# A change to a kernel

A Trainium2 kernel in raw Bass. Each change is traced through the code before it is run; then its result is given, and at the end why.

## The inputs

From the reference program:

~~~python
D_MODEL = 2048
BATCH = 1
SEQ = 256
DEPTH = 1
MIX_WIDTH = D_MODEL
DIFF_WIDTH = MIX_WIDTH // 2
MLA_WIDTH = MIX_WIDTH - DIFF_WIDTH
DH_DIFF = 64
DV_DIFF = 2 * DH_DIFF
H_DIFF = DIFF_WIDTH // DV_DIFF
QK_NOPE = 128
QK_ROPE = 64
QK_HEAD = QK_NOPE + QK_ROPE
V_MLA = 128
H_MLA = MLA_WIDTH // V_MLA
Q_LORA = 512
KV_LORA = 256
ROPE_THETA = 10000.0
D_FF = ((8 * D_MODEL + 3 * 256 - 1) // (3 * 256)) * 256
REL_BUCKETS = 32
REL_MAX_DIST = 128
Q_BLOCK = 128
EPS = 1e-6
Q_DIFF_COLS = H_DIFF * 2 * DH_DIFF
K_DIFF_COLS = H_DIFF * 2 * DH_DIFF
V_DIFF_COLS = H_DIFF * DV_DIFF
IN_COLS = Q_DIFF_COLS + K_DIFF_COLS + V_DIFF_COLS + Q_LORA + KV_LORA + QK_ROPE
N_MEM = 256
BRANCH_W = 1024
N_BRANCH = 3
CHUNK = 128
SG_GROUPS = 8
SG_GROUP_W = BRANCH_W // SG_GROUPS
SSM_GROUP_W = 16
SSM_GROUPS = BRANCH_W // SSM_GROUP_W
SSM_STATE = 64
XA_HEADS = 4
XA_HEAD_DIM = BRANCH_W // XA_HEADS
N_IN = 7 * BRANCH_W + N_BRANCH * D_MODEL
DT_MIN = 1e-3
DT_MAX = 1e-1
EIG_CLIP = 1e-4
def setup_inputs(seed=0):
    out = dict(first_inputs(seed))
    for name, value in second_inputs(seed + 1).items():
        if name != "x":
            out[name + "_2"] = value
    return out
def setup_inputs(seed=0):
    import zlib
    import numpy as np
    out = dict(_drawn_inputs(seed))
    spreads = {}
    factors = {'g_norm1': 8.0,
     'g_q_diff': 8.0,
     'g_k_diff': 8.0,
     'lambda_vecs': 8.0,
     'g_subln': 23.774,
     'g_q_a': 8.0,
     'g_kv_a': 8.0,
     'g_q_mla': 8.0,
     'g_k_mla': 8.0,
     'g_norm2': 7.068,
     'mem_norm_g_2': 41.711,
     'sg_ln_g_2': 42.456,
     'sg_ln_b_2': 64.0,
     'ssm_a_re_2': 64.0,
     'ssm_a_im_2': 26.352,
     'ssm_log_dt_2': 27.616,
     'ssm_b_re_2': 35.032,
     'ssm_b_im_2': 37.008,
     'ssm_c_re_2': 36.416,
     'ssm_c_im_2': 37.72,
     'glu_w_2': 27.0,
     'glu_b_2': 64.0,
     'pre_norm_g_2': 4.963,
     'post_norm_g_2': 8.0,
     'sg_w_2': 2.723,
     'sg_b_2': 8.0,
     'ssm_d_2': 8.0}
    for name, (base, spread) in spreads.items():
        noise = np.random.default_rng([zlib.crc32(name.encode()), seed]).standard_normal(out[name].shape)
        drawn = base * np.exp(spread * noise) if base else spread * noise
        out[name] = __import__('jax').numpy.asarray(drawn.astype(out[name].dtype))
    for name, factor in factors.items():
        out[name] = (out[name] * factor).astype(out[name].dtype)
    return out
~~~

## The kernel

This version passes the check below. Parts that the changes do not touch are left out, as marked.

~~~python
from contextlib import ExitStack, contextmanager
import numpy as np
import concourse.bass as bass
from concourse import mybir
F32 = mybir.dt.float32
F32R = mybir.dt.float32r
ALU = mybir.AluOpType
ACT = mybir.ActivationFunctionType
AXX = mybir.AxisListType.X
P = 128
SEQ = 256
TT = SEQ // P
D = 2048
KD = D // P
W = 512
# ... lines 16 to 19 left out
BW = 1024
IN2 = 7 * BW + 3 * D
SLOTS = 4
RING = 4
AW = 2 * W
LAMBDA_INIT = 0.2
# ... lines 26 to 40 left out
SMALL_DMAS = 8
S0 = "gggg"
# ... lines 43 to 46 left out
IN_ORDER = (6, 7, 0, 1, 2, 3, 4, 5)
G8 = "gggggggg"
B2 = "bbg" * 8
B7 = "gbgbgbgbgbgbgbg"
N0 = "gbgbgbgbgbgbgg"
D_EVEN = "gbgbgbgbgbgbgbgb"
D_FIRST = "ggggggggbbbbbbbb"
D_LATE = "ggggbbgbbgbbgbbg"
RING_AGAIN = (8, 9)
BY_RING = 7
QUARTERS = 4
TAU = 64
# ... lines 59 to 65 stand in the diff
          "a0", "a1", "a2", "a3", "read2", "x0", "x1", "x2", "x3", "read3", "y00", "y01", "y10", "y11", "b0", "b1", "b2", "b3",
          "m0", "m1", "m2", "m3", "m4", "m5", "m6", "m7"])
TILE = {name: k for k, name in enumerate(TILES)}
# ... lines 69 to 71 left out
class Place:
    SERIES = ("raw", "ring", "fold", "unit", "block", "chunk", "ada", "head", "norm", "tanh", "high", "link")
    def __init__(self, engine, name, link):
        self.engine, self.name, self.sem = engine, name, link
        self.n = dict.fromkeys(self.SERIES, 0)
        self.i, self.per = None, {}
    def at(self, series, ahead=0):
        v = self.n[series] + ahead
        return v if self.i is None or not self.per.get(series) else self.i * self.per[series] + v
    def step(self, series, k=1):
        self.n[series] += k
    def slot(self, series, slots):
        assert self.i is None or self.per.get(series, 0) % slots == 0
        return self.n[series] % slots
    def behind(self, start, u):
        return start + u - self.n["unit"]
    def landed(self):
        v = 16 * (self.n["raw"] // SLOTS + 1)
        return v if self.i is None else self.i * (16 * self.per["raw"] // SLOTS) + v
    def link(self, ins):
        ins.then_inc(self.sem, 1)
        self.step("link")
        self.engine.wait_ge(self.sem, self.at("link"))
    @contextmanager
    def loop(self, key, count, **per):
        if self.sem is not None:
            per["link"] = LINKS.get((self.name, key), 0)
        before = dict(self.n)
# ... lines 100 to 108 left out
def build(nc, t, out):
    ctx = ExitStack()
    with ctx:
        def sb(name, shape, dt=F32, stack=ctx):
            return stack.enter_context(nc.sbuf_tensor(name, shape, dt))
        def sem(name):
            return ctx.enter_context(nc.semaphore(name))
        sb("front", [P, 96])
        raw = sb("raw", [P, SLOTS, 2, W])
        w_hi = sb("w_hi", [P, SLOTS, 2, W], F32R)
        w_lo = sb("w_lo", [P, SLOTS, 2, W], F32R)
        x_hi = sb("x_hi", [P, KD, SEQ], F32R)
        x_lo = sb("x_lo", [P, KD, SEQ], F32R)
        kv_mem = sb("kv_mem", [P, 4096])
        mem_kT = kv_mem[:, 0:2048].rearrange("p (k t) -> p k t", t=SEQ)
        mem_v = kv_mem[:, 2048:4096].rearrange("p (a n) -> p a n", a=TT)
# ... lines 125 to 127 left out
        ident = sb("ident", [P, P])
# ... lines 129 to 133 left out
        mod_cols = sb("mod_cols", [P, 4, KD])
        comb = sb("comb", [P, 3, KD])
# ... lines 136 to 138 left out
        stats = sb("stats", [P, 12, TT])
        head_stats = sb("head_stats", [P, 64])
        lam = sb("lam", [P, 8])
# ... lines 142 to 152 left out
        def col(name, k=0, n=1):
            at = ROWS[name][0] + k
            return cols[:, at:at + n]
        with ExitStack() as ph:
# ... lines 157 to 164 stand in the diff
            lv_rows = sb("lv_rows", [P, 4, 64], stack=ph)
            rb_rows = sb("rb_rows", [32, HD], stack=ph)
            rb_wide = sb("rb_wide", [32, P], stack=ph)
            onehot = sb("onehot", [32, W], stack=ph)
            rb_line = sb("rb_line", [P, W], stack=ph)
# ... lines 170 to 234 left out
        wide_c = [prep[:, (4 + k) * BW:(5 + k) * BW] for k in range(2)]
        sgw = prep[:, BW:2 * BW].rearrange("p (g n) -> p g n", n=P)
# ... lines 237 to 239 left out
        psum = ctx.enter_context(nc.psum_tensor("psum", [P, 8, W], F32))
        line_dram = nc.dram_tensor("rel_line", (HD, P, W), F32, kind="Internal").ap()
        x1_dram = nc.dram_tensor("x1_kept", (P, TT * D), F32, kind="Internal").ap()
# ... lines 243 to 248 stand in the diff
        tile_free = [sem("tile0_free"), sem("tile1_free")]
        chunks_turned, chunks_high, chunks_taken = sem("chunks_turned"), sem("chunks_high"), sem("chunks_taken")
        ada_summed, ada_taken = sem("ada_summed"), sem("ada_taken")
        norm_asked, norm_given = sem("norm_asked"), sem("norm_given")
# ... lines 253 to 255 left out
        rows_in, mem_in, x_in, small_in, gate_b_in = (sem(n) for n in ("rows_in", "mem_in", "x_in", "small_in", "gate_b_in"))
        consts_set, c_tanh = sem("consts_set"), sem("c_tanh")
        mem_scaled, x_scaled, comb_set = sem("mem_scaled"), sem("x_scaled"), sem("comb_set")
        line_summed, line_set, line_out, bias_in = (sem(n) for n in ("line_summed", "line_set", "line_out", "bias_in"))
        heads_spread = sem("heads_spread")
        lam_dots, lam_exp = sem("lam_dots"), sem("lam_exp")
# ... lines 262 to 276 left out
        y_summed, y_squared, y_poly, y_tanh, y_set = (sem("y_" + n) for n in ("summed", "squared", "poly", "tanh", "set"))
# ... lines 278 to 282 left out
        def tok_view(x):
            return x.rearrange("(a p) n -> p a n", p=P)
        def pair(p):
            return psum[:, 2 * p:2 * p + 2, :]
        block = ctx.enter_context(nc.Block())
        @block.sync
        def _(sp):
            pl = Place(sp, "sp", None)
            views = {n: rows_view(t[n]) for n in (
                "w_ada", "w_in", "w_q_b", "w_kv_b", "w_out", "w_gate", "w_up", "w_down", "xa_wk", "xa_wv",
                "w_in_2", "glu_w", "w_branch", "w_out_2")}
            def walk(name, k, c, width=W):
# ... lines 295 to 300 stand in the diff
                    if kind == "b":
                        s = pl.slot("ring", RING)
                        sp.wait_ge(ring_used, pl.at("ring", 1))
                        sp.dma_start(ring[:, s, :], views["w_ada"][:, k, c:c + AW]).then_inc(ring_landed[s], 16)
                        pl.step("ring")
# ... lines 306 to 312 stand in the diff
                        pl.step("fold")
                    else:
                        name, k, c, width = next(src)
                        sp.dma_start(raw[:, s, :, 0:width], views[name][:, k:k + 2, bass.ds(c, width)]).then_inc(landed[s], 16)
                    pl.step("raw")
            def first_weights():
                for name, c in (("xa_wk", 0), ("xa_wv", 0), ("xa_wk", W), ("xa_wv", W)):
                    for k in range(0, KD, 2):
                        yield name, k, c, W
                for b in IN_ORDER:
# ... lines 323 to 333 stand in the diff
            load(A4)
            for b in range(3):
                load(C_Q[b], walk("w_q_b", 0, b * W, W))
            for b in range(4):
                load("g", walk("w_kv_b", 0, b * W, W))
            load(A8)
            for b in range(4):
                if b == 0:
                    load(D_FIRST[:8], walk("w_out", 0, 0, W))
                    sp.wait_ge(head_done, 2 + 16)
# ... lines 344 to 375 left out
            with pl.loop("w_out_2", 2, raw=16) as i:
                load(S0 + S0, walk("w_out_2", 0, i * 2 * W, W))
                load(S0 + S0, walk("w_out_2", 0, i * 2 * W + W, W))
            for a in range(TT):
                for h in range(2):
                    sp.wait_ge(out_set, 2 * a + h + 1)
                    sp.dma_start(tok_view(out)[:, a, h * BW:(h + 1) * BW], out_t[:, a, h * BW:(h + 1) * BW]).then_inc(stored, 16)
            sp.wait_ge(stored, 16 * 2 * TT)
        @block.tensor
# ... lines 385 to 391 stand in the diff
            pe.sem_inc(chunks_taken, 2)
            pe.sem_inc(ada_taken, 1)
            pe.sem_inc(head_done, 2)
            pe.sem_inc(tanh_used, 1)
            def turn(srcs, rows=P):
                bank = 4 + pl.slot("chunk", 2)
                pe.wait_ge(chunks_taken, pl.at("chunk", 1))
                for j, src in enumerate(srcs):
                    r = src.shape[0]
                    last = pe.transpose(psum[0:src.shape[1], bank, j * P:j * P + r], src, ident[0:r, 0:r])
                last.then_inc(chunks_turned, 1)
                pl.step("chunk")
            def turn_all(x, tiles):
                for k in range(0, tiles, 2):
                    turn([x[:, a, (k + j) * P:(k + j + 1) * P] for j in range(2) for a in range(TT)])
            def operand_ready():
                pe.wait_ge(chunks_taken, pl.at("chunk", 2))
            def banks_free():
                operand_ready()
                pe.wait_ge(pair_taken[0], (pl.n["block"] + 1) // 2 + 1)
                pe.wait_ge(pair_taken[1], pl.n["block"] // 2 + 1)
            state = {}
            def begin(hi, lo, tile, units, width=W):
                state.update(hi=hi, lo=lo, tile=tile, u=0, units=units, width=width)
            def multiply(seg):
                for kind in seg:
                    if kind != "g":
                        pl.step("fold")
                        pl.step("ring" if kind == "b" else "raw")
                        continue
                    pl.step("raw")
                    b, u, units, width = pl.slot("block", 2), state["u"], state["units"], state["width"]
                    if u == 0:
                        pe.wait_ge(pair_taken[b], pl.at("block", 0) // 2 + 1 if pl.i is None else taken_value(b))
                    pe.wait_ge(raw_used, pl.at("raw", SLOTS))
                    s = pl.slot("unit", SLOTS)
                    for a in range(TT):
                        for kk in range(2):
                            k = state["tile"] + 2 * u + kk
                            cut = slice(a * P, (a + 1) * P)
                            for n, (x, w) in enumerate(((state["hi"], w_hi), (state["lo"], w_hi), (state["hi"], w_lo))):
                                last = pe.matmul(pair(b)[:, a, 0:width], x[:, k, cut], w[:, s, kk, 0:width],
                                                 start=(u == 0 and kk == 0 and n == 0),
                                                 stop=(u == units - 1 and kk == 1 and n == 2))
                    last.then_inc(units_multiplied, 1)
                    pl.step("unit")
                    state["u"] += 1
                    if state["u"] == units:
                        pl.step("block")
            def taken_value(b):
                return pl.i * (pl.per["block"] // 2) + (pl.n["block"] // 2 + 1)
            def sum_ada():
                g = pl.n["ada"]
                if g < BY_RING:
                    pe.wait_ge(ring_used, RING + KD * (g + 1))
                elif g in RING_AGAIN:
                    pe.wait_ge(ring_used, RING + KD * (g + 1 - RING_AGAIN[0] + BY_RING))
                else:
                    pe.wait_ge(raw_used, pl.at("raw", SLOTS))
                pe.wait_ge(ada_taken, pl.at("ada", 1))
                at = sums_of(g)
                if g // 2 in (2, 5):
                    for j in range(2):
                        last = pe.matmul(psum[:, 6 + j, :], ones[:, :], at[:, j * W:(j + 1) * W], start=True, stop=True)
                else:
                    for j in range(8):
# ... lines 458 to 480 stand in the diff
                for u in range(8):
# ... lines 482 to 510 stand in the diff
                pe.wait_ge(chunks_taken, pl.at("chunk", 1))
                for j, k in enumerate((18, 8, 13, 20, 21)):
                    last = pe.transpose(psum[:, bank, j * 32:(j + 1) * 32], sm[:, k, :], ident[0:32, 0:32])
                last.then_inc(chunks_turned, 1)
                pl.step("chunk")
# ... lines 516 to 519 left out
            for n in range(1, 8):
                begin(x_hi, x_lo, 0, 8, in_width(IN_ORDER[n]))
                seg = B7 if n < 7 else G8
# ... lines 523 to 538 left out
            def turn_first():
                pe.wait_ge(ada_taken, pl.at("ada", 1))
                pe.wait_ge(chunks_taken, pl.at("chunk", 2))
# ... lines 542 to 546 left out
            def score_first():
                for s, bank in enumerate((0, 5)):
                    pe.wait_ge(head_taken, s + 1)
                    if s == 0:
                        pe.wait_ge(pair_taken[0], (pl.n["block"] + 1) // 2 + 1)
# ... lines 552 to 611 left out
            pe.wait_ge(pair_taken[0], (pl.n["block"] + 1) // 2 + 1)
            pe.wait_ge(chunks_taken, pl.at("chunk", 2))
            pe.wait_ge(head_max, 2)
            turn_diff(2)
            pe.wait_ge(pair_taken[1], pl.n["block"] // 2 + 1)
# ... lines 617 to 829 left out
            pe.wait_ge(chunks_taken, pl.at("chunk", 1))
# ... lines 831 to 847 left out
            pe.wait_ge(tile_free[0], TILE["B2"] // 2 + 1)
# ... lines 849 to 961 left out
        def _(act):
            pl = Place(act, "act", act_link)
            act.dma_start(ident[:, :], t["ident"]).then_inc(c_in, 16)
            for name, source in WIDE_ROWS.items():
# ... lines 966 to 973 stand in the diff
                        s, r = pl.slot("unit", SLOTS), pl.slot("raw", SLOTS)
                        act.wait_ge(landed[r], pl.landed())
                        act.wait_ge(units_multiplied, pl.at("unit", 1))
                        act.activation(w_hi[:, s, :, 0:width], raw[:, r, :, 0:width], ACT.Copy).then_inc(hi_ready, 1)
                        pl.step("unit")
                    pl.step("raw")
            def high(hi, scales=None, shifts=None, bank=None):
                c = pl.slot("chunk", 2)
                act.wait_ge(chunks_turned, pl.at("chunk", 1))
                if bank is None:
                    bank = 4 + c
                else:
                    act.wait_ge(chunks_taken, pl.at("chunk", 1))
                if scales is None:
                    src = psum[:, bank, :]
                else:
# ... lines 990 to 993 left out
                    src = turned[:, c, :]
                act.activation(hi, src.rearrange("p (k t) -> p k t", t=SEQ), ACT.Copy).then_inc(chunks_high, 1)
                pl.step("chunk")
            def high_all(hi, tiles, scale=None, shift=None):
                for k in range(0, tiles, 2):
                    high(hi[:, k:k + 2, :], scale and [scale(k), scale(k + 1)], shift and [shift(k), shift(k + 1)])
            def high_and_split(hi, kinds, scale=None, shift=None):
                for k in range(0, KD, 2):
                    high(hi[:, k:k + 2, :], scale and [scale(k), scale(k + 1)], shift and [shift(k), shift(k + 1)], 4 + k // 2 % 4)
                    split(kinds)
            def skip_chunks(n):
                pl.step("chunk", n)
            def all_multiplied():
                act.wait_ge(units_multiplied, pl.at("unit", SLOTS))
            def copy_out(dst, beyond, width=W):
                p = pl.slot("block", 2)
# ... lines 1010 to 1015 stand in the diff
            def tanh_out(dst, beyond):
                p = pl.slot("block", 2)
                act.wait_ge(units_multiplied, pl.at("unit", SLOTS - beyond))
                act.wait_ge(tanh_used, pl.at("tanh", 1))
                act.activation(dst, pair(p), ACT.Tanh, scale=0.5).then_inc(tanh_ready, 1)
                pl.step("tanh")
            def mean_square(x, junk, slot):
                for a in range(TT):
                    last = act.activation(junk[a], x[:, a, :], ACT.Square, accum_out=stats[:, slot, a:a + 1])
                    if a == 0:
                        pl.link(last)
                last.then_inc(norm_asked, 1)
# ... lines 1028 to 1077 stand in the diff
                return proj[:, :, b * W:b * W + in_width(b)]
            def evicted():
                act.wait_ge(pair_taken[0], taken_count(0))
                act.wait_ge(pair_taken[1], taken_count(1))
            def square_latent():
                for slot, lo, hi in ((3, 3072, 3584), (4, 3584, 3840)):
                    for a in range(TT):
                        last = act.activation(squares[:, a, 0:hi - lo], proj[:, a, lo:hi], ACT.Square, accum_out=stats[:, slot, a:a + 1])
# ... lines 1086 to 1088 left out
            def square_heads(a):
                act.activation(squares[:, a, :], proj[:, a, 0:D], ACT.Square).then_inc(qk_squared, 1)
            def high_latent(k):
                high(c_hi[:, k:k + 2, :], [col("g_q_a", k + j) if k < 4 else col("g_kv_a", k - 4 + j) for j in range(2)])
            def take_weights(s, dst, h):
                act.wait_ge(head_wT, h)
                act.activation(dst, psum[:, 4 * s, :], ACT.Copy).then_inc(head_wT_taken, 1)
            def begin_diff(ahead):
                for s in range(2):
# ... lines 1098 to 1100 left out
                    act.activation(stT[:, s, 0, SEQ:2 * SEQ], psum[:, bank, SEQ:2 * SEQ], ACT.Identity,
                                   scale=col("g_k_diff")).then_inc(head_taken, 1)
# ... lines 1103 to 1112 left out
            for n in range(1, 8):
                width = in_width(IN_ORDER[n])
# ... lines 1115 to 1142 left out
            def square_out():
                for s in range(2):
                    take_weights(s, stT[:, s, 1, :], pl.at("head", s + 1))
                for s in range(2):
                    act.wait_ge(head_out, pl.at("head", s + 1))
                    for a in range(TT):
                        last = act.activation(staged[:, s, 4 + a, :], psum[:, 4 * s + 3, a * P:(a + 1) * P], ACT.Square,
                                              scale=P ** -0.5, accum_out=stats[:, 5 + s, a:a + 1])
                    last.then_inc(norm_asked, 1)
            def high_diff(i):
                for s in range(2):
                    act.wait_ge(head_oT, pl.at("head", s + 1))
                    pl.link(act.activation(turned[:, s, 0:SEQ], psum[:, 4 * s + 3, 256:512], ACT.Identity, scale=comb[:, 2, 0:1]))
                    act.activation(x_hi[:, i * 2 + s:i * 2 + s + 1, :], turned[:, s, 0:SEQ].unsqueeze(1), ACT.Copy).then_inc(head_high, 1)
# ... lines 1157 to 1216 left out
            def high_mla(i):
                for s in range(2):
                    act.wait_ge(head_oT, pl.at("head", s + 1))
                    act.activation(x_hi[:, i * 2 + 8 + s:i * 2 + 9 + s, :], psum[:, 4 * s + 1, 256:512].unsqueeze(1),
                                   ACT.Copy).then_inc(head_high, 1)
# ... lines 1222 to 1242 left out
            for b in range(4):
                seg = D_FIRST if b == 0 else D_LATE if b == 2 else D_EVEN
# ... lines 1245 to 1256 left out
            def ffn_body(seg, at=None):
                split(seg + seg + S0)
                if at is not None:
                    high_hidden(at)
                    act.wait_ge(chunks_turned, pl.at("chunk", 0))
# ... lines 1262 to 1452 left out
            act.wait_ge(units_multiplied, first + BR0_END + SLOTS)
# ... lines 1454 to 1465 left out
            for k in range(4):
                act.activation(yb_hi[:, 2 * k:2 * k + 2, :], uT[:, 2 * k:2 * k + 2, :], ACT.Copy, scale=0.5).then_inc(yb_high, 1)
            up_to(204)
            branch_gate()
            for b in range(2):
                up_to(212 + 4 * b)
                act.wait_ge(glu_summed, b + 1)
                act.activation(th, th, ACT.Tanh, scale=0.5).then_inc(tanh_ready, 1)
# ... lines 1474 to 1476 left out
            act.wait_ge(units_multiplied, first + BR2_END + SLOTS)
# ... lines 1478 to 1480 left out
            act.wait_ge(units_multiplied, first + GLU_END + SLOTS)
# ... lines 1482 to 1491 left out
            for b in range(4):
                split("g" * max(0, first + min(F_END + 8 * b + 8 + LEAD, OUT_END) - pl.n["unit"]))
                p = pl.slot("block", 2)
                act.wait_ge(units_multiplied, first + F_END + 8 * b + 8 + SLOTS)
# ... lines 1496 to 1502 left out
        def _(dve):
            pl = Place(dve, "dve", dve_link)
            link = pl.link
            def work(seg, width=W):
                for kind in seg:
                    r = pl.slot("raw", SLOTS)
                    if kind == "g":
                        s = pl.slot("unit", SLOTS)
                        dve.wait_ge(hi_ready, pl.at("unit", 1))
                        dve.tensor_tensor(w_lo[:, s, :, 0:width], raw[:, r, :, 0:width], w_hi[:, s, :, 0:width].bitcast(F32),
                                          ALU.subtract).then_inc(raw_used, 1)
                        pl.step("unit")
                    else:
                        g, k = pl.n["fold"] // KD, pl.n["fold"] % KD
                        to, c = sums_of(g), c_act[:, 2, k:k + 1]
                        if kind == "b":
                            s = pl.slot("ring", RING)
                            src = ring[:, s, :]
                            dve.wait_ge(ring_landed[s], 16 * (pl.n["ring"] // RING + 1))
                            dve.wait_ge(ring_used, pl.at("ring", RING))
                            before = g - 1 if g < BY_RING else g
                        else:
                            src = raw[:, r, :, :].rearrange("p a n -> p (a n)")
                            dve.wait_ge(landed[r], pl.landed())
                            dve.wait_ge(raw_used, pl.at("raw", SLOTS))
                            before = g
                        if k:
                            last = dve.scalar_tensor_tensor(to, src, c, to, ALU.mult, ALU.add)
                        else:
                            if before > 0:
                                dve.wait_ge(ada_summed, before)
                            last = dve.tensor_scalar(to, src, c, None, ALU.mult)
                        pl.step("fold")
                        if kind == "b":
                            last.then_inc(ring_used, 1)
                            pl.step("ring")
                            continue
                        last.then_inc(raw_used, 1)
                    pl.step("raw")
            def take_ada(g):
                dve.wait_ge(ada_summed, g + 1)
                if g // 2 in (2, 5):
                    c = g % 2 * AW
                    row = gate_row[:, c:c + AW].rearrange("p (a n) -> p a n", a=2)
                    dve.tensor_tensor(row, psum[:, 6:8, :], row, ALU.add).then_inc(ada_taken, 1)
                else:
                    m, c = {0: 0, 1: 1, 3: 2, 4: 3}[g // 2], g % 2 * 8
                    dve.tensor_tensor(mod_cols[:, m, c:c + 8], psum[:, 6, 0:8], b_cols[:, 8 * g:8 * g + 8], ALU.add).then_inc(ada_taken, 1)
            def low(hi, lo, from_turned=False, bank=None):
                c = pl.slot("chunk", 2)
                src = turned[:, c, :] if from_turned else psum[:, 4 + c, :]
                dve.wait_ge(chunks_high, pl.at("high", 1))
                dve.tensor_tensor(lo, src.rearrange("p (k t) -> p k t", t=SEQ), hi.bitcast(F32), ALU.subtract).then_inc(chunks_taken, 1)
                pl.step("chunk")
                pl.step("high")
# ... lines 1558 to 1564 left out
            def plain(copies):
                c = pl.slot("chunk", 2)
                dve.wait_ge(chunks_turned, pl.at("chunk", 1))
                for dst, lo, n in copies:
                    last = dve.tensor_copy(dst, psum[:, 4 + c, lo:lo + n])
                last.then_inc(chunks_taken, 1)
                pl.step("chunk")
            plain([(col("c", 0, KD), 0, KD)])
            dve.wait_ge(c_tanh, 1)
# ... lines 1574 to 1612 stand in the diff
                cut = slice(64 * g, 64 * g + 64)
                dve.tensor_scalar(sm[:, 3, cut], sm[:, 2, cut], ldt[:, g:g + 1], None, ALU.mult)
                last = dve.tensor_scalar(sm[:, 4, cut], sm[:, 1, cut], ldt[:, g:g + 1], None, ALU.mult)
            link(last)
            link(dve.tensor_scalar(row(5), row(4), 1.0 / (2 * np.pi), ROUND, ALU.mult, ALU.add))
            link(dve.tensor_scalar(row(5), row(5), ROUND, None, ALU.subtract))
            link(dve.scalar_tensor_tensor(row(6), row(5), -TWO_PI[0], row(4), ALU.mult, ALU.add))
# ... lines 1620 to 1626 stand in the diff
            dve.scalar_tensor_tensor(row(12), row(7), 2.0, row(11), ALU.mult, ALU.mult)
            dve.scalar_tensor_tensor(row(13), row(7), 1.0, row(11), ALU.add, ALU.mult)
            link(dve.tensor_tensor(row(14), row(9), row(9), ALU.mult))
            link(dve.scalar_tensor_tensor(row(15), row(14), 2.0, row(13), ALU.mult, ALU.mult))
            dve.tensor_tensor(row(16), row(12), row(15), ALU.subtract)
# ... lines 1632 to 1639 left out
            link(dve.tensor_tensor(row(20), row(20), row(21), ALU.add))
            link(dve.tensor_tensor(row(20), row(20), row(22), ALU.mult))
            dve.tensor_tensor(row(21), row(17), row(2), ALU.mult)
# ... lines 1643 to 1652 stand in the diff
                for slot, lo, hi in ((3, 3072, 3584), (4, 3584, 3840)):
                    for a in range(TT):
                        last = dve.tensor_scalar(proj[:, a, lo:hi], proj[:, a, lo:hi], stats[:, slot, a:a + 1], None, ALU.mult)
# ... lines 1656 to 1664 left out
            def stage_diff(i, s, ahead=0):
                dve.wait_ge(norm_given, heads_given + i + ahead + 1)
                if i + ahead:
                    dve.wait_ge(head_turned, 2 * (i + ahead - 1) + s + 1)
                for n in range(2):
                    h = 2 * (i + ahead) + s
                    src = proj[:, :, 1024 * n + P * h:1024 * n + P * (h + 1)].rearrange("p a (c d) -> p a c d", c=2)
# ... lines 1672 to 1685 left out
            for n in range(1, 8):
                seg, width = B7 if n < 7 else G8, in_width(IN_ORDER[n])
                if n == 1:
                    work(seg[:4])
                    c = pl.slot("chunk", 2)
                    dve.wait_ge(chunks_turned, pl.at("chunk", 1))
                    dve.tensor_copy(ssm_cols[:, :, :].rearrange("p k j -> p (k j)"), psum[:, 4 + c, 0:160]).then_inc(chunks_taken, 1)
# ... lines 1693 to 1732 left out
            def take_out(s, h, from_turned, dst, src):
                dve.wait_ge(head_high, h)
                dve.tensor_tensor(dst, src.unsqueeze(1), from_turned, ALU.subtract).then_inc(head_done, 1)
# ... lines 1736 to 1749 left out
            def scale_diff():
                for s in range(2):
                    dve.wait_ge(norm_given, pl.at("norm", s + 1))
# ... lines 1753 to 1832 left out
            dve.wait_ge(norm_given, pl.at("norm", 2))
# ... lines 1834 to 1908 left out
            for b in range(4):
                seg = D_FIRST if b == 0 else D_LATE if b == 2 else D_EVEN
# ... lines 1911 to 2411 left out
        def _(pool):
# ... lines 2413 to 2417 left out
            for name, (at, n) in ROWS.items():
                if name in WIDE_ROWS:
                    continue
                src = t[lines.get(name, name)]
# ... lines 2422 to 2599 left out
~~~

## The check

Each version is built for the chip and then run in the instruction-level simulator with its race detector on. The run must end, and the outputs must be finite and agree with the reference within bounds. A version can fail by a data race, a semaphore race, a deadlock, NaN or inf, wrong values, a read of memory that it has not written, or a refusal by the build. The simulator fills memory that was never written with NaN and refuses most reads of bytes that still belong to an earlier tile.

## Change 1, to the kernel above

~~~diff
--- before.py
+++ after.py
@@ -59,7 +59,10 @@
 PHASE_BLOCKS = SEQ // TAU
 LEAD = 4
 DOWN2 = 40
-DOWN1_END = 32 + 64 + 10 + 32 + 6 * 16 + 4 * 12
+MEM_UNITS = 4 * (D // 2 // P)
+MEM_ORDER = "bbbbbbbb" + "gggg" + "bbbbbbbb" + "bbg" * 24 + "gggg" + "bbbb"
+MEM_SUMS = {8: 0, 16: 1, 22: 2, 28: 3}
+DOWN1_END = 64 + 10 + 32 + 6 * 16 + 4 * 12
 XG_END, BR0_END, BR2_END, GLU_END, F_END, OUT_END = 112, 160, 208, 216, 264, 296
 TILES = (["bx0", "bx1", "bx2", "bx3", "B0", "B1", "B2", "B3", "C0", "C1", "C2", "C3", "G0", "G1", "z0", "z1", "z2", "z3",
           "read0", "q0", "q1", "s0", "w0", "s1", "q2", "o0", "w1", "s2", "q3", "o1", "w2", "s3", "o2", "w3", "o3", "read1",
@@ -157,8 +160,8 @@
             x_tok = sb("x_tok", [P, TT, D], stack=ph)
             m_tok = sb("m_tok", [P, TT, D], stack=ph)
             ring = sb("ring", [P, RING, AW], stack=ph)
-            k_tok = sb("k_tok", [P, TT, BW], stack=ph)
-            junk0 = sb("junk0", [P, D], stack=ph)
+            mem_T = sb("mem_T", [P, KD, SEQ], stack=ph)
+            k_tok = m_tok[:, 0, :].rearrange("p (a n) -> p a n", a=TT)
             acc_b = sb("acc_b", [P, AW], stack=ph)
             b_rows = sb("b_rows", [96, P], stack=ph)
             v_rows = sb("v_rows", [NROWS, P], stack=ph)
@@ -243,6 +246,7 @@
         landed = [sem(f"landed{i}") for i in range(SLOTS)]
         ring_landed = [sem(f"ring_landed{i}") for i in range(RING)]
         ring_used = sem("ring_used")
+        mem_used = sem("mem_used")
         raw_used, hi_ready, units_multiplied = sem("raw_used"), sem("hi_ready"), sem("units_multiplied")
         pair_taken = [sem("pair0_taken"), sem("pair1_taken")]
         tile_full, tile_high = sem("tile_full"), sem("tile_high")
@@ -295,6 +299,16 @@
                 while True:
                     yield name, k, c, width
                     k += 2
+            def load_mem(seg, src):
+                for kind in seg:
+                    if kind == "b":
+                        load("b")
+                        continue
+                    s = pl.slot("raw", SLOTS)
+                    sp.wait_ge(mem_used, pl.at("raw", 1))
+                    name, k, c, width = next(src)
+                    sp.dma_start(raw[:, s, :, :], views[name][:, k:k + 2, c:c + width]).then_inc(landed[s], 16)
+                    pl.step("raw")
             def load(seg, src=None):
                 for kind in seg:
                     k, c = pl.n["fold"] % KD, pl.n["fold"] // KD * AW
@@ -306,7 +320,10 @@
                         pl.step("fold")
                         continue
                     s = pl.slot("raw", SLOTS)
-                    sp.wait_ge(raw_used, pl.at("raw", 1))
+                    if pl.i is None and pl.n["raw"] < MEM_UNITS + SLOTS:
+                        sp.wait_ge(mem_used, pl.at("raw", 1))
+                    else:
+                        sp.wait_ge(raw_used, pl.at("raw", 1))
                     if kind == "a":
                         sp.dma_start(raw[:, s, :, :].rearrange("p a n -> p (a n)"),
                                      views["w_ada"][:, k, c:c + AW]).then_inc(landed[s], 16)
@@ -323,11 +340,8 @@
                     for k in range(0, KD, 2):
                         yield "w_in", k, b * W, in_width(b)
             ahead = first_weights()
-            load("bbbbgggg", ahead)
-            load("b" * KD)
-            for m in range(3):
-                load(B2, ahead)
-            load(G8 + N0, ahead)
+            load_mem(MEM_ORDER, ahead)
+            load(N0, ahead)
             for b in range(1, 6):
                 load(B7, ahead)
             load("gbgbgb" + "g" * 9, ahead)
@@ -385,7 +399,8 @@
         def _(pe):
             pl = Place(pe, "pe", None)
             pe.sem_inc(units_multiplied, SLOTS)
-            pe.sem_inc(raw_used, SLOTS)
+            pe.sem_inc(raw_used, SLOTS + MEM_UNITS)
+            pe.sem_inc(mem_used, SLOTS)
             pe.sem_inc(ring_used, RING)
             pe.sem_inc(pair_taken[0], 1)
             pe.sem_inc(pair_taken[1], 1)
@@ -458,23 +473,40 @@
                         last = pe.matmul(psum[:, 6, j:j + 1], at[:, j * P:(j + 1) * P], ones[:, 0:1], start=True, stop=True)
                 last.then_inc(ada_summed, 1)
                 pl.step("ada")
+            def turn_chunk(x, before, u, ready=None):
+                if u >= 4:
+                    pe.wait_ge(chunks_taken, 2 + before + u - 3)
+                if ready:
+                    ready(u)
+                for j in range(2):
+                    for a in range(TT):
+                        last = pe.transpose(psum[:, 4 + u % 4, (2 * j + a) * P:(2 * j + a + 1) * P],
+                                            x[:, a, (2 * u + j) * P:(2 * u + j + 1) * P], ident[:, :])
+                last.then_inc(chunks_turned, 1)
+                pl.step("chunk")
+            def multiply_mem(units):
+                for _ in range(units):
+                    n = pl.n["raw"]
+                    u, b, r = n % 8, pl.slot("block", 2), pl.slot("raw", SLOTS)
+                    if u == 0:
+                        pe.wait_ge(pair_taken[b], pl.n["block"] // 2 + 1)
+                    pe.wait_ge(landed[r], pl.landed())
+                    for a in range(TT):
+                        for kk in range(2):
+                            last = pe.matmul(pair(b)[:, a, :], mem_T[:, 2 * u + kk, a * P:(a + 1) * P], raw[:, r, kk, :],
+                                             start=(u == 0 and kk == 0), stop=(u == 7 and kk == 1))
+                    last.then_inc(mem_used, 1)
+                    pl.step("raw")
+                    if u == 7:
+                        pl.step("block")
+                    if n + 1 in MEM_SUMS and MEM_SUMS[n + 1] < 3:
+                        sum_ada()
             def turn_and_multiply(x, kinds, ready=None, between=None):
                 before = pl.n["chunk"]
                 operand_ready()
                 pe.wait_ge(ada_taken, pl.at("ada", 1))
-                def turn_chunk(u):
-                    if u >= 4:
-                        pe.wait_ge(chunks_taken, 2 + before + u - 3)
-                    if ready:
-                        ready(u)
-                    for j in range(2):
-                        for a in range(TT):
-                            last = pe.transpose(psum[:, 4 + u % 4, (2 * j + a) * P:(2 * j + a + 1) * P],
-                                                x[:, a, (2 * u + j) * P:(2 * u + j + 1) * P], ident[:, :])
-                    last.then_inc(chunks_turned, 1)
-                    pl.step("chunk")
                 for u in range(4):
-                    turn_chunk(u)
+                    turn_chunk(x, before, u, ready)
                 if between:
                     between()
                 begin(x_hi, x_lo, 0, 8)
@@ -482,29 +514,32 @@
                     pe.wait_ge(chunks_taken, 2 + before + u + 1)
                     multiply(kinds[u] if isinstance(kinds, list) else kinds)
                     if u + 4 < 8:
-                        turn_chunk(u + 4)
+                        turn_chunk(x, before, u + 4, ready)
             pe.wait_ge(c_in, 16 * 2)
             turn([v_rows[0:KD, :]])
             pe.wait_ge(consts_set, 3)
             pe.wait_ge(rows_in, 16 * ROW_DMAS)
             pe.wait_ge(wide_rows_in, 16 * len(WIDE_ROWS))
             turn([b_rows[:, :], v_rows[:, :]])
+            pe.wait_ge(mem_in, 16)
+            operand_ready()
+            before_mem = pl.n["chunk"]
+            for u in range(4):
+                turn_chunk(m_tok, before_mem, u)
+            for u in range(8):
+                pe.wait_ge(chunks_taken, 2 + before_mem + u + 1)
+                multiply_mem(1)
+                if u + 4 < 8:
+                    turn_chunk(m_tok, before_mem, u + 4)
             pe.wait_ge(small_in, 16 * SMALL_DMAS)
             pe.wait_ge(heads_spread, 1)
             pe.matmul(psum[:, 7, :], rb_wide[:, :], onehot[:, :], start=True, stop=True).then_inc(line_summed, 1)
-            multiply("b" * KD)
-            pe.wait_ge(mem_scaled, 2)
-            turn_all(m_tok, KD)
+            multiply_mem(20)
+            multiply(MEM_ORDER.replace("g", ""))
             sum_ada()
-            operand_ready()
-            for m in range(3):
-                begin(x_hi, x_lo, 0, 8)
-                multiply(B2)
-                sum_ada()
-            begin(x_hi, x_lo, 0, 8)
-            multiply(G8[:4])
+            pe.wait_ge(line_set, 1)
             pe.wait_ge(x_scaled, 2)
-            turn_and_multiply(x_tok, ["gb"] * 6 + ["g"] * 2, between=lambda: multiply(G8[4:]))
+            turn_and_multiply(x_tok, ["gb"] * 6 + ["g"] * 2, between=lambda: multiply_mem(4))
             def turn_steps():
                 pe.wait_ge(steps_set, 1)
                 bank = 4 + pl.slot("chunk", 2)
@@ -966,8 +1001,9 @@
                 at, n = ROWS[name]
                 act.dma_start(v_rows[at:at + n, :], t[source].rearrange("(k n) -> k n", n=P)).then_inc(
                     c_in if name == "c" else wide_rows_in, 16)
+                if name == "c":
+                    act.dma_start(m_tok[:, :, :], tok_view(t["mem_2"])).then_inc(mem_in, 16)
             act.dma_start(b_rows[:, :], t["b_ada"].rearrange("(k n) -> k n", n=P)).then_inc(wide_rows_in, 16)
-            act.dma_start(m_tok[:, :, :], tok_view(t["mem_2"])).then_inc(mem_in, 16)
             def split(seg, width=W):
                 for kind in seg:
                     if kind == "g":
@@ -1010,6 +1046,13 @@
                 act.wait_ge(units_multiplied, pl.at("unit", SLOTS - beyond))
                 act.activation(dst, pair(p)[:, :, 0:width], ACT.Copy).then_inc(pair_taken[p], 1)
                 pl.step("block")
+            def copy_mem(dst, block):
+                p = pl.slot("block", 2)
+                act.wait_ge(mem_used, SLOTS + 8 * (block + 1))
+                for a in range(TT):
+                    last = act.activation(dst[:, a, :], pair(p)[:, a, :], ACT.Copy, scale=stats[:, 0, a:a + 1])
+                last.then_inc(pair_taken[p], 1)
+                pl.step("block")
             def taken_count(p):
                 n = pl.n["block"]
                 return (n + 1 - p) // 2 + 1
@@ -1028,50 +1071,46 @@
                 pl.step("norm")
             act.wait_ge(chunks_taken, 2 + 1)
             act.activation(c_act[:, 0, :], col("c", 0, KD), ACT.Tanh, scale=0.5).then_inc(c_tanh, 1)
+            skip_chunks(2)
+            act.wait_ge(chunks_taken, 2 + 2)
+            for u in range(8):
+                act.wait_ge(chunks_turned, pl.at("chunk", 1))
+                for j in range(2):
+                    last = act.activation(mem_T[:, 2 * u + j, :], psum[:, 4 + u % 4, j * SEQ:(j + 1) * SEQ], ACT.Identity,
+                                          scale=col("mem_g", 2 * u + j))
+                last.then_inc(chunks_taken, 1)
+                pl.step("chunk")
+                if u == 0:
+                    act.dma_start(x_tok[:, :, :], tok_view(t["x"])).then_inc(x_in, 16)
             act.wait_ge(mem_in, 16)
-            mean_square(m_tok, [junk0[:, :], junk0[:, :]], 0)
-            act.dma_start(x_tok[:, :, :], tok_view(t["x"])).then_inc(x_in, 16)
-            act.wait_ge(norm_given, 1)
-            for a in range(TT):
-                act.activation(m_tok[:, a, :], m_tok[:, a, :], ACT.Copy, scale=stats[:, 0, a:a + 1]).then_inc(mem_scaled, 1)
+            spread = x_hi[:, :, :].rearrange("p (a k) t -> p a (k t)", a=TT)
+            squared = [spread[:, a, :] for a in range(TT)]
+            mean_square(m_tok, squared, 0)
             act.wait_ge(small_in, 16 * SMALL_DMAS)
             act.activation(ldt[:, :], ldt[:, :], ACT.Exp).then_inc(dt_ready, 1)
-            skip_chunks(2)
-            act.wait_ge(chunks_taken, 2 + 2)
-            high_all(x_hi, KD, lambda k: col("mem_g", k))
             act.wait_ge(x_in, 16)
             act.wait_ge(norm_asked, 1)
-            mean_square(x_tok, [junk0[:, :], junk0[:, :]], 1)
-            split(S0)
+            mean_square(x_tok, squared, 1)
             act.wait_ge(lam_dots, 1)
             act.activation(lam[:, 2:4], lam[:, 0:2], ACT.Exp).then_inc(lam_exp, 1)
             act.wait_ge(norm_given, 2)
             for a in range(TT):
                 act.activation(x_tok[:, a, :], x_tok[:, a, :], ACT.Copy, scale=stats[:, 1, a:a + 1]).then_inc(x_scaled, 1)
-            split(S0 + S0)
-            copy_out(k_tok[:, :, 0:W], 4)
-            split(S0 + S0)
-            copy_out(mem_v[:, :, 0:W], 4)
-            split(S0 + S0)
-            copy_out(k_tok[:, :, W:2 * W], 4)
-            split(S0)
+            copy_mem(k_tok[:, :, 0:W], 0)
             act.wait_ge(angles_set, 1)
             act.activation(sm[:, 7, :], sm[:, 3, :], ACT.Tanh, scale=0.5)
             act.activation(sm[:, 8, :], sm[:, 6, :], ACT.Sin)
             act.activation(sm[:, 9, :], sm[:, 6, :], ACT.Sin, scale=0.5).then_inc(sines_set, 1)
+            copy_mem(mem_v[:, :, 0:W], 1)
+            copy_mem(k_tok[:, :, W:2 * W], 2)
+            pl.step("raw", MEM_UNITS)
             act.wait_ge(comb_set, 1)
-            xa_end = pl.n["unit"] + SLOTS
-            split("ggg")
-            act.wait_ge(units_multiplied, xa_end)
             for k in range(0, KD, 2):
                 high(x_hi[:, k:k + 2, :], [comb[:, 0, k + j:k + j + 1] for j in range(2)], [mod_cols[:, 0, k + j:k + j + 1] for j in range(2)],
                      4 + k // 2 % 4)
-                if k == 0:
-                    split("g")
-                elif k == 4:
-                    copy_out(mem_v[:, :, W:2 * W], 4)
-                elif k > 4:
-                    split("g" if k < 14 else "")
+                split("g" if k < 12 else "gg" if k == 12 else "")
+                if k == 6:
+                    copy_mem(mem_v[:, :, W:2 * W], 3)
             skip_chunks(1 + 4)
             act.wait_ge(chunks_taken, pl.at("chunk", -3))
             def cols_of(b):
@@ -1574,39 +1613,21 @@
             dve.wait_ge(chunks_taken, pl.at("chunk", 2))
             link(dve.scalar_tensor_tensor(c_act[:, 1, :], c_act[:, 0, :], 1.0, col("c", 0, KD), ALU.add, ALU.mult))
             link(dve.tensor_scalar(c_act[:, 2, :], c_act[:, 1, :], 0.5, None, ALU.mult))
-            work("bbbb")
+            work("b" * 6)
             plain([(b_cols[:, :], 0, 96), (cols[:, KD:], P + KD, NROWS - KD)])
             dve.wait_ge(chunks_taken, pl.at("chunk", 2))
             link(dve.tensor_scalar(comb[:, 2, 0:1], col("g_subln"), 1.0 - LAMBDA_INIT, None, ALU.mult))
-            work("bbbb")
-            dve.wait_ge(line_summed, 1)
-            dve.tensor_copy(rb_line[:, :], psum[:, 7, :]).then_inc(line_set, 1)
+            pl.step("chunk", 8)
+            work("b" * 4)
+            dve.wait_ge(small_in, 16 * SMALL_DMAS)
             lv = lv_rows[:, :, :].rearrange("p (a b) n -> p a b n", b=2)
             link(dve.tensor_tensor(lv[:, :, 0, :], lv[:, :, 0, :], lv[:, :, 1, :], ALU.mult))
             dve.tensor_reduce(lam[:, 0:2], lv[:, :, 0, :], AXX, ALU.add).then_inc(lam_dots, 1)
             def row(k):
                 return sm[:, k, :]
-            for k in range(0, KD, 2):
-                work("b")
-                low(x_hi[:, k:k + 2, :], x_lo[:, k:k + 2, :], True)
-            work("bbg" * 2)
-            take_ada(0)
+            work("b" * 6)
             pl.step("norm", 2)
-            work("bbg" * 6)
-            work("bbg" * 2)
-            take_ada(1)
-            pl.step("block", 4)
-            dve.wait_ge(lam_exp, 1)
-            link(dve.tensor_tensor(lam[:, 4:5], lam[:, 2:3], lam[:, 3:4], ALU.subtract))
-            link(dve.tensor_scalar(lam[:, 5:6], lam[:, 4:5], LAMBDA_INIT, -1.0, ALU.add, ALU.mult))
-            work("bbg" * 6)
-            work("bbg" * 2)
-            take_ada(2)
-            work("bbg" * 6)
-            work(S0)
-            take_ada(3)
-            dve.wait_ge(ada_taken, 1 + 4)
-            dve.scalar_tensor_tensor(comb[:, 0, :], mod_cols[:, 1, :], 1.0, col("g_norm1", 0, KD), ALU.add, ALU.mult).then_inc(comb_set, 1)
+            work("b" * 4)
             dve.wait_ge(dt_ready, 1)
             link(dve.tensor_scalar(row(2), row(0), -1e-4, None, ALU.min))
             for g in range(2):
@@ -1620,7 +1641,16 @@
             link(dve.scalar_tensor_tensor(row(6), row(5), -TWO_PI[1], row(6), ALU.mult, ALU.add))
             link(dve.scalar_tensor_tensor(row(6), row(5), -TWO_PI[2], row(6), ALU.mult, ALU.add))
             dve.tensor_scalar(row(6), row(6), 3.1415925, -3.1415925, ALU.min, ALU.max).then_inc(angles_set, 1)
-            work(S0)
+            work("b" * 4)
+            take_ada(0)
+            dve.wait_ge(line_summed, 1)
+            dve.tensor_copy(rb_line[:, :], psum[:, 7, :]).then_inc(line_set, 1)
+            work("b" * 4)
+            dve.wait_ge(lam_exp, 1)
+            link(dve.tensor_tensor(lam[:, 4:5], lam[:, 2:3], lam[:, 3:4], ALU.subtract))
+            link(dve.tensor_scalar(lam[:, 5:6], lam[:, 4:5], LAMBDA_INIT, -1.0, ALU.add, ALU.mult))
+            work("b" * 8)
+            take_ada(1)
             dve.wait_ge(sines_set, 1)
             link(dve.tensor_scalar(row(10), row(7), -1.0, 1.0, ALU.mult, ALU.add))
             link(dve.reciprocal(row(11), row(10)))
@@ -1643,10 +1673,17 @@
             link(dve.tensor_tensor(row(23), row(16), row(1), ALU.mult))
             link(dve.tensor_tensor(row(21), row(21), row(23), ALU.subtract))
             dve.tensor_tensor(row(21), row(21), row(22), ALU.mult).then_inc(steps_set, 1)
-            work("ggg")
+            work("b" * 16)
+            take_ada(2)
+            work("b" * 12)
+            pl.step("block", 4)
+            pl.step("raw", MEM_UNITS)
+            take_ada(3)
+            dve.wait_ge(ada_taken, 1 + 4)
+            dve.scalar_tensor_tensor(comb[:, 0, :], mod_cols[:, 1, :], 1.0, col("g_norm1", 0, KD), ALU.add, ALU.mult).then_inc(comb_set, 1)
             for k in range(0, KD, 2):
                 low(x_hi[:, k:k + 2, :], x_lo[:, k:k + 2, :], True)
-                work({2: "b", 4: "b", 12: "g", 14: ""}.get(k, "gb"))
+                work("bg" if k < 12 else "g")
             dve.wait_ge(gate_b_in, 16)
             def scale_latent():
                 dve.wait_ge(norm_given, pl.at("norm", 2))
~~~

### Trace

1. Hunks in the diff's order.
 - Constants: `MEM_UNITS = 4 * (D // 2 // P)` = 32, `MEM_ORDER`, `MEM_SUMS`; `DOWN1_END` drops its 32.
 - SBUF: `mem_T` [P,16,256] added, `junk0` removed, `k_tok` becomes a view of `m_tok[:, 0, :]`.
 - Semaphore `mem_used` added.
 - SP: `load_mem` added; `load` waits on `mem_used` while raw < 36; the first loads become `load_mem(MEM_ORDER)` and `load(N0)`.
 - PE: `raw_used` starts at 36, `mem_used` at 4. `turn_chunk` is hoisted and `multiply_mem` multiplies fp32 `mem_T` by `raw` into banks 0 to 3. Sums stay in bank 6, the line in bank 7.
 - ACT: the `mem_2` load moves earlier, `mem_T` is written from banks 4 to 7, squares go into `x_hi`, and `copy_mem` evicts with the scale.
 - DVE: order of folds, `take_ada`, lambda and step arithmetic; `low` for memory is gone.

2. Space: `mem_T` adds 16·256·4 = 16384 bytes per partition. `junk0` frees 8192 and the separate `k_tok` frees 2·1024·4 = 8192. The net is zero.

3. Slot protocol of `raw`. SP loads n = 4 after `mem_used` ≥ 5, which is the initial 4 plus unit 0. At n = 35 it waits for 36 = 4 + 32, the last memory unit. At n = 36 it waits for `raw_used` ≥ 37, the initial 36 plus the first DVE release. On PE, `multiply` steps raw to 33 and waits 33 + 4 = 37, again the first release. ACT and DVE both step raw by 32. The handover values agree.

4. Does `k_tok` overwrite `m_tok` too early? The first `copy_mem` waits for `mem_used` ≥ 12, so all 8 units are done. PE issued `turn_chunk` 4..7 before units 4..7, and each of those units waited `chunks_taken`, so all transposes had completed. ACT's own reads in `mean_square(m_tok, ...)` end before `norm_given` ≥ 2, which ACT waits for. This closes. The scale `stats[:, 0, a:a+1]` is also behind that wait.

5. Squares into `x_hi`: the view is [P,2,2048], matching `x_tok`. The second pass follows `norm_asked` ≥ 1 and `high` follows `norm_given` ≥ 2. PE reads `x_hi` only after that. `mem_T` is written before `chunks_taken`, which PE awaits per unit as `2 + before_mem + u + 1`. Closed.

6. Can the memory stage deadlock through the ring? DVE folds 6, 4, 6, 4 (20), then needs `dt_ready`, which ACT gives after the eight `mem_T` chunks. Those need only units 0..3, loaded as the first `gggg` after 8 b. After 24 folds DVE wants ada sum 0, made by PE after unit 7. Unit 7's load stands behind 16 + 8 = 24 b, the last of which needs 20 ring releases; met. At 36 folds `take_ada(0)` is past and `take_ada(1)` comes next, so the total before it is 6+4+6+4+4+4+8 = 36. It needs unit 15, whose load stands behind 16 + 24 = 40 b, needing 36 releases; exactly met. At 52 folds sum 2 needs unit 21, behind 52 b; met. At 64 folds sum 3 needs unit 27, behind 64 b; met. No cycle here.

7. PSUM banks. `multiply_mem` block 2 waits `pair_taken[0]` ≥ 2, given by `copy_mem` 0. The line goes to bank 7 after unit 7 waited for all eight chunk reads; x chunks reach bank 7 only after `line_set`. Closed.

8. Do b counts balance? SP: `MEM_ORDER` has 8 + 8 + 48 + 4 = 68, `N0` has 6, five `B7` give 35, the tail "gbgbgb" gives 3: 112. DVE: 6+4+6+4+4+4+8+16+12 = 64, then 6 in the `low` loop for k < 12, then six `B7` give 42: 112. These agree. PE steps 68 rather than 64, but `sum_ada` uses constants with `KD * (g + 1)` on the ring, and `multiply` makes no wait for b.

9. Do g counts balance? Before the change SP loaded 4 ("bbbbgggg") + 24 (three `B2`) + 8 (`G8`) + 8 (`N0`) + 40 (five `B7`) + 12 ("gbgbgb" + nine g) = 96, which is 32 memory units plus 8 blocks of 8 for `w_in`. After the change: `MEM_ORDER` has 4 + 24 + 4 = 32, `N0` 8, `B7` 40, tail 12: 92. The consumers: 32 in `multiply_mem`; 8 in `turn_and_multiply` (`["gb"] * 6 + ["g"] * 2`); then for n = 1..7 six `B7` and one `G8`, 56. Total 96. ACT's new `split` calls give 6 + 2 = 8 for the first block, and DVE's `work("bg" if k < 12 else "g")` gives 6 + 2 = 8, so both also expect 64 `w_in` units.

10. Could the four missing loads be elsewhere? The old `G8` carried four memory units and four `w_in` units ahead. `MEM_ORDER` keeps only the memory four, and the tail line is unchanged. The next statement is `load(A4)`, and it does not draw from `ahead`. The last four units of `w_in` block 5 are therefore never loaded.

11. Follow it on. Before `A4`, SP has issued raw 0..91; the consumers take 0..95 as memory and `w_in`. Slots 92..95 receive whatever SP issues next. The `landed` values match by number, so ACT accepts them and the product is wrong. Everything later is shifted by four raw positions. SP's later sequence is unchanged and formerly balanced, so its total is four short. ACT's last `split` units for `w_out_2` wait for `landed[r]` values four loads beyond the last DMA. Those never come, `out_set` does not complete, and SP stays at `sp.wait_ge(out_set, ...)`. Middle consumer lines are left out, but the diff does not alter them.

12. Ranking: the misfed weights make wrong values on the way, but outputs are compared only after the run ends. The shortage of four loads is certain on every schedule and stops the run. The forecast is a hang, with wrong values as the lesser alternative; steps 3 to 7 show no earlier race.

Verdict before the run: it deadlocks (chance of passing: 4 in 100).

### Result

The version deadlocked.

~~~text
DeadlockException: Deadlock detected!
simulate(): machine quiescent with 46 timeline(s) still parked — deadlock:
  core 0 I-12297: parked on SemWait { wait: SyncWait { sync_type: semaphore, id: 102, ant_name: Some("landed2"), wait_mode: sem_ge_imm, wait_value: Some(512), wait_reg: None }, receive_overhead_ns: 4 }
  core 0 I-15589: parked on SemWait { wait: SyncWait { sync_type: semaphore, id: 111, ant_name: Some("hi_ready"), wait_mode: sem_ge_imm, wait_value: Some(79), wait_reg: None }, receive_overhead_ns: 7 }
  core 0 I-18141: parked on SemWait { wait: SyncWait { sync_type: semaphore, id: 124, ant_name: Some("norm_asked"), wait_mode: sem_ge_imm, wait_value: Some(21), wait_reg: None }, receive_overhead_ns: 35 }
  core 0 I-3970: parked on SemWait { wait: SyncWait { sync_type: semaphore, id: 110, ant_name: Some("raw_used"), wait_mode: sem_ge_imm, wait_value: Some(131), wait_reg: None }, receive_overhead_ns: 29 }
[cut]
~~~

## Trying a fix

Steps 9 and 10 found this: 92 loads against 96. `landed2` at 512 and `raw_used` at 131 both belong to raw position 126, `hi_ready` at 79 to unit 78. SP, four short, has issued 0..125 and stopped before position 126, earlier than step 11 says.

~~~diff
--- before.py
+++ after.py
@@ -342,5 +342,5 @@
             ahead = first_weights()
             load_mem(MEM_ORDER, ahead)
-            load(N0, ahead)
+            load("gggg" + N0, ahead)
             for b in range(1, 6):
                 load(B7, ahead)
~~~

The four `w_in` loads return ahead of `N0`, so 32 + 4 + 8 + 40 + 12 = 96 and the generator ends exactly. Positions 32..35 wait on `mem_used` 33..36, which units 28 to 31 give without needing these loads; position 36 takes `raw_used` 37. The 68 b before them need only 64 folds. No space changes. The remaining risk is a late race or wrong value in left-out lines that the stop hid; a pass is likely. Chance of passing: 85 in 100.

The patched version passed the check.

The run confirms that the patched program ends with outputs in bounds and no race reported; it was not run on a chip. Where SP had stopped rests partly on left-out lines, and the pass does not test it. The patch cures the fault: it restores the four missing loads and gives up nothing of the change. Four more g in the tail line would restore the same total, but that was not tried.

## Why change 1 failed

The rule is a balance: every raw position that the consumers step past must have one load from SP, of the same kind and in the same order. The `SLOTS` counters match loads to users by number only, so a shortage shifts all later weights before it stops anything. Before the change the old `G8` ahead of `N0` carried four memory units and the first four of `w_in`, which kept the balance.

The b loads of `D_FIRST`, which SP issues after its eight g, turn the shift into a cycle: the fifth of them waits for a ring slot that DVE frees only after these `w_out` units, and the fifth `w_out` unit waits for a load that SP issues only after those b loads. A chip would also hang, by the code's counts. Not run.

The trace in hindsight. The forecast was right, and steps 9 and 10 decided it.

Step 11 is false in where it stops: "SP stays at `sp.wait_ge(out_set, ...)`" and "ACT's last `split` units for `w_out_2` wait". The run parked at raw load 126, unit 78, long before `w_out_2`; SP stands in the b loads of `D_FIRST`, before load 126. That step leaned on left-out consumer lines and missed that SP's b loads of `D_FIRST` wait for `ring_used`.

The ring counts of steps 6 and 8 recount correctly (64 folds, 112 ring loads). The patched version keeps those lines and passed, which settles them for the simulator only.

To carry over. When a load order shared by one issuing queue and several consumers is rewritten, count the units per kind on every side across the whole replaced region. Then look for the first later wait of the issuer that depends on consumers now short of loads.
